# A change to a kernel

A Trainium2 kernel in raw Bass. Each change is traced through the code before it is run; then its result is given, and at the end why.

## The inputs

From the reference program:

~~~python
D_MODEL = 1024
BATCH = 1
SEQ = 256
DEPTH = 1
CHUNK = 64
Q_BLOCK = 128
MEM_LEN = 256
EPS = 1e-6
MLA_HEADS = 4
MLA_Q_RANK = 256
MLA_KV_RANK = 128
MLA_NOPE = 64
MLA_ROPE = 32
MLA_V = 128
ROPE_THETA = 10000.0
FOX_HEADS = 4
FOX_DIM = 64
CHK_HEADS = 4
CHK_DIM = 64
CHK_LEFT = 8
BAND = (CHK_LEFT + 1) * CHUNK
REL_MAX = 128
REL_SIZE = (CHUNK - 1) + REL_MAX + 1
A_WIDTH = MLA_HEADS * MLA_V
B_WIDTH = FOX_HEADS * FOX_DIM
C_WIDTH = CHK_HEADS * CHK_DIM
MIX_WIDTH = A_WIDTH + B_WIDTH + C_WIDTH
IN_SIZES = (MLA_Q_RANK, MLA_KV_RANK, MLA_ROPE,
            B_WIDTH, B_WIDTH, B_WIDTH, FOX_HEADS,
            C_WIDTH, C_WIDTH, C_WIDTH)
IN_WIDTH = sum(IN_SIZES)
IN_SPLIT_POINTS = tuple(int(v) for v in np.cumsum(IN_SIZES)[:-1])
CROSS_HEADS = 4
CROSS_DIM = 128
CROSS_WIDTH = CROSS_HEADS * CROSS_DIM
FFN_HIDDEN = ((-(-(8 * D_MODEL) // 3) + 255) // 256) * 256
DEPTH_2 = 2
N_EVEN = (DEPTH_2 + 1) // 2
N_ODD = DEPTH_2 // 2
GM_GROUPS = 4
GM_CH = D_MODEL // 8
def setup_inputs(seed=0):
    out = dict(first_inputs(seed))
    for name, value in second_inputs(seed + 1).items():
        if name != "x":
            out[name + "_2"] = value
    return out
def setup_inputs(seed=0):
    import zlib
    import numpy as np
    out = dict(_drawn_inputs(seed))
    spreads = {}
    factors = {'norm_cross': 8.0,
     'norm_mem': 6.01,
     'norm_mix_2': 5.898,
     'norm_ffn_2': 38.6,
     'ev_g_v_2': 41.723,
     'ev_b_s_2': 30.842,
     'ev_pool_scale_2': 22.169,
     'od_lam_q1_2': 64.0,
     'od_lam_k1_2': 64.0,
     'od_lam_q2_2': 131.375,
     'od_lam_k2_2': 7.397,
     'od_g_sub_2': 200.0,
     'final_norm_2': 22.5,
     'norm_ffn': 5.046}
    for name, (base, spread) in spreads.items():
        noise = np.random.default_rng([zlib.crc32(name.encode()), seed]).standard_normal(out[name].shape)
        drawn = base * np.exp(spread * noise) if base else spread * noise
        out[name] = jnp.asarray(drawn.astype(out[name].dtype))
    for name, factor in factors.items():
        out[name] = (out[name] * factor).astype(out[name].dtype)
    return out
~~~

## The kernel

This version passes the check below. Parts that the changes do not touch are left out, as marked.

~~~python
from contextlib import ExitStack
import numpy as np
import concourse.bass as bass
from concourse import mybir
P = 128
D = 1024
KT = D // P
T = 256
NB = T // P
EPS = 1e-6
NEG = -1e30
MLA_H, NOPE, ROPE, MLA_V = 4, 64, 32, 128
# ... lines 13 to 18 left out
SUB = 2.0 ** -40
SUB_MAX = 2.0 ** 26
# ... lines 21 to 35 left out
GROUP = 4
P_SLOTS = 4
CHOICE_TILES, GATE_TILES = 14, 12
# ... lines 39 to 51 left out
def _plan():
    order = [("win", i) for i in range(5)] + [("mla",), ("ck",), ("cv",), ("wo", 0), ("wo", 1), ("wcq",), ("wco",)]
    order += [("gu", i) for i in range(FT // 2)] + [("down", i) for i in range(6)]
    order += [("ev", 0), ("ev", 1), ("ev", 2), ("evs",), ("evo", 0), ("evo", 1)] + [("pq", 0, i) for i in range(4)]
    order += [("od", i) for i in range(6)] + [("odo", 0), ("odo", 1)] + [("pq", 1, i) for i in range(4)]
    return order
STREAM = _plan()
# ... lines 59 to 68 stand in the diff
SIZE |= {("win", i): KT * (WIN[i + 1] - WIN[i]) for i in range(5)}
def gate_steps(g):
# ... lines 71 to 75 left out
def program(nc, d, out):
    ctx = ExitStack()
    with ctx:
        def sb(name, n, dt=F32):
            return ctx.enter_context(nc.sbuf_tensor(name, [P, n], dt))
        sems = {}
        def sem(name):
            if name not in sems:
                sems[name] = ctx.enter_context(nc.semaphore(name))
            return sems[name]
        shared = (("HN", NB * D), ("HT", KT * T), ("ring", SLOTS * SLOT),
                  ("arena", T * NKEYS))
        with ExitStack() as whole_floats:
            hn_flat, ht_flat, ring, arena = [whole_floats.enter_context(nc.sbuf_tensor(name, [P, n], F32))[:, :] for name, n in shared]
        hn_r, ht_r, ring_r = [sb(f"{name}_rounded", n, F32R)[:, :] for name, n in shared[:3]]
        parts_at = 13600
# ... lines 92 to 95 left out
        HN = hn_flat.rearrange("p (b n) -> p b n", b=NB)
        HT = ht_flat.rearrange("p (k t) -> p k t", k=KT)
        X = sb("X", NB * D)[:, :].rearrange("p (b n) -> p b n", b=NB)
# ... lines 99 to 101 left out
        MOD = sb("MOD", 96)
        vec = sb("vec", 64)
# ... lines 104 to 107 left out
        ps = ctx.enter_context(nc.psum_tensor("ps", [P, 8, 512], F32))
        def col(name, i=0, n=None):
            a, w = COLS[name]
            return cols[:, a + i:a + i + (w if n is None else n)]
# ... lines 112 to 119 left out
        def r3(a, n):
            return a.rearrange("p (a b) -> p a b", a=n)
# ... lines 122 to 161 left out
        ffn.take(2 * FT * T)
        act_high, act_low = [r3(act_parts_r[:, i * FT * T:(i + 1) * FT * T], FT) for i in range(2)]
# ... lines 164 to 169 stand in the diff
        vg = r3(two.take(2 * 512), NB)
        vn = r3(two.take(2 * 512), NB)
        pl = r3(two.take(2 * 512), NB)
        bs_row = r3(two.take(4 * P), 4)
        pl_t = r3(two.take(4 * T), 4)
        ws_m = r3(two.take(4 * P), 4)
        diag_2 = two.take(D)
        bn = two.take(2 * 8)
# ... lines 178 to 192 left out
        do = r3(three.take(2 * D), NB)
# ... lines 194 to 197 left out
        diag_3 = three.take(D)
# ... lines 199 to 222 left out
        eps = small[:, 0:1]
# ... lines 224 to 233 left out
        newton = sb("newton", 32)
        def norm(src, dst, segs, junk=None):
            return dict(src=src, dst=dst, segs=segs, junk=junk or dst)
        whole = [(0, D)]
        NORMS = {
            "mix": norm(lambda b: X[:, b, :], lambda b: HN[:, b, :], whole),
            "mem": norm(lambda b: mem[:, b, :], lambda b: mem[:, b, :], whole,
                        lambda b: mem_t.rearrange("p k t -> p (k t)")[:, b * D:(b + 1) * D]),
            "lat": norm(lambda b: pa[:, b, 0:384], lambda b: lat_n[:, b, :], [(0, 256), (256, 384)]),
            "y": norm(lambda b: ymix[:, b, :], lambda b: HN[:, b, :], [(0, 512), (512, 768), (768, 1024)]),
# ... lines 244 to 258 left out
        ss, rms, rstd = stat[:, 0:76], stat[:, 76:152], stat[:, 152:228]
# ... lines 260 to 268 left out
        def unit_of(kind, b, g=0):
# ... lines 270 to 300 left out
            else:
# ... lines 302 to 306 left out
                u["scale"], u["dv"], u["mask"] = 0.125, 128, causal_3
                u["out"] = do[:, b, 2 * g * P:(2 * g + 2) * P]
# ... lines 309 to 315 stand in the diff
                u["no"] = n
                sbuf, pbuf, ptbuf = (s_buf3, p_buf3, pt_buf3) if u["kind"] == "diff" else (s_buf, p_buf, pt_buf)
# ... lines 318 to 321 left out
        released = {}
        def weights(name):
            s = chunk_no[name] % SLOTS
            return ring[:, s * SLOT:s * SLOT + SIZE.get(name, SLOT)]
# ... lines 326 to 330 left out
        def wait_weights(eng, name):
            i = chunk_no[name]
            eng.wait_ge(sem(f"arrived{i % SLOTS}"), 16 * (i // SLOTS + 1))
        def tile(name):
            return ps[:, tile_no[name] % 8, :]
        def wait_tile(eng, name):
            i = tile_no[name]
            eng.wait_ge(sem(f"filled{i % 8}"), i // 8 + 1)
            return tile(name)
        def drained(ins, name):
            ins.then_inc(sem(f"drained{tile_no[name] % 8}"), 1)
        def wait_drained(eng, name):
            i = tile_no[name]
            eng.wait_ge(sem(f"drained{i % 8}"), i // 8 + 1)
# ... lines 345 to 362 left out
        def mod(l, i):
            return MOD[:, 48 * l + 8 * i:48 * l + 8 * i + 8]
# ... lines 365 to 368 left out
        def _(pe):
            def claim(name):
                i = len(tile_no)
                tile_no[name] = i
                if i >= 8:
                    pe.wait_ge(sem(f"drained{i % 8}"), i // 8)
                return ps[:, i % 8, :]
            def publish(ins, name):
                ins.then_inc(sem(f"filled{tile_no[name] % 8}"), 1)
                return sem(f"filled{tile_no[name] % 8}"), tile_no[name] // 8 + 1
# ... lines 379 to 396 left out
            def rows_in_parts(name):
                pe.wait_ge(sem("ht_parts"), 8)
                w = parts(name)
                for b in range(NB):
                    t = claim((name, b))
# ... lines 402 to 413 stand in the diff
            def turned(chunk, name, src, w, n, norm=None):
                for i in range(n // 256):
                    t = claim((name, i))
                    for j in range(2):
                        for k in range(KT):
                            if norm is not None and i == j == k % 4 == 0:
                                for b in range(NB):
                                    wait_drained(pe, (norm, b, k))
# ... lines 422 to 424 left out
            def turn(norm, nk=KT):
                n = NORMS[norm]
                for b in range(NB):
                    pe.wait_ge(sem("normed"), NB * n["no"] + b + 1)
# ... lines 429 to 466 left out
            def attention(units):
                scores(units[0])
                scores(units[1])
                for i, u in enumerate(units):
                    turn_probs(u)
                    if i + 2 < len(units):
                        scores(units[i + 2])
                    values(u)
            def spread(name, diag, n=8):
                pe.wait_ge(sem("diag"), SPREADS[name] + 1)
                for i in range(0, n, 4):
                    t = claim(("spread", name, i))
                    for k in range(i, i + 4):
                        mm = pe.matmul(t[:, (k - i) * P:(k - i + 1) * P], ones, diag[:, k * P:(k + 1) * P], start=True, stop=True)
                    publish(mm, ("spread", name, i))
# ... lines 482 to 510 left out
            pe.wait_ge(sem("stored"), STORED["win"])
# ... lines 512 to 521 left out
            pe.wait_ge(sem("stored"), STORED["wcq"])
# ... lines 523 to 566 left out
                        pe.wait_ge(sem("stored"), STORED[f"pq_{l}_{h}"])
# ... lines 568 to 653 left out
            turn("mix_0")
            wait_weights(pe, ("ev", 0))
            turned(("ev", 0), ("ev", 0), HT, r3(weights(("ev", 0)), KT), 512, norm="mix_0")
            for i in (1, 2):
# ... lines 658 to 666 stand in the diff
                for j in range(2):
                    for s in range(NB):
# ... lines 669 to 692 stand in the diff
            rows(("od", 0), ("od", 0), HT, r3(weights(("od", 0)), KT), 512, norm="mix_1")
            for i in range(1, 6):
                rows_in_parts(("od", i))
            for a in range(2):
                pe.wait_ge(sem("roped"), 2 + a)
# ... lines 698 to 706 stand in the diff
            experts(1)
            pe.wait_ge(sem("diag"), SPREADS["end2"] + 1)
# ... lines 709 to 713 left out
        def _(act):
            own = [0]
            def step(ins):
                own[0] += 1
# ... lines 718 to 727 stand in the diff
                    for i, (lo, hi) in enumerate(n["segs"]):
                        step(act.activation(n["junk"](b)[:, lo:hi], n["src"](b)[:, lo:hi], ACT.Square, accum_out=ss[:, c + i:c + i + 1]))
                    settle()
                    for i, j, width in widths(n["segs"]):
                        ins = act.activation(rms[:, c + i:c + j], ss[:, c + i:c + j], ACT.Sqrt, bias=vec[:, 58:59] if name == "sub" else eps,
                                             scale=1.0 / width)
                        if j == ns:
                            ins.then_inc(sem("rooted"), 1)
                        else:
                            step(ins)
            scratch = list(unused)
            def load_table(func):
                step(act.activation(scratch.pop(), unit, func))
            def gain_second(name, g, shift):
                for i in range(0, KT, 4):
                    t = wait_tile(act, (name, 1, i))
                    for k in range(i, i + 4):
                        ins = act.activation(HT[:, k, P:2 * P], t[:, (k - i) * P:(k - i + 1) * P], ACT.Identity,
                                             bias=shift[:, k:k + 1], scale=g[:, k:k + 1])
# ... lines 747 to 753 left out
            def stored(name):
                last = name_of_last[0]
                i = tile_no[last]
                act.wait_ge(sem(f"drained{i % 8}"), i // 8 + 1)
                act.sem_inc(sem("stored"), 1)
            name_of_last = [None]
            def put(dst, name, func=ACT.Copy, src=None):
                store(dst, name, func, src)
                name_of_last[0] = name
            def high_part(name):
# ... lines 764 to 768 left out
                act.activation(weights_high(name), weights(name), ACT.Copy).then_inc(sem("weights_high"), 1)
# ... lines 770 to 775 left out
            def put_probs(u):
                for half in range(2):
                    put(u["pt"][:, 2 * half:2 * half + 2].rearrange("p m a q -> p (m a q)"), ("pt", u["no"], half))
# ... lines 779 to 793 stand in the diff
            for b in range(NB):
                put(pa[:, b, :], (("win", 0), b), src=lambda t: t[:, 0:416])
            i = tile_no[(("win", 0), 1)]
            act.wait_ge(sem(f"drained{i % 8}"), i // 8 + 1)
# ... lines 798 to 832 left out
            act.wait_ge(sem("y_ready"), 1)
# ... lines 834 to 844 left out
            for b in range(NB):
                put(cross_t[:, :, b * P:(b + 1) * P], ("cross_t", b, 0), src=lambda t: r3(t, 4))
                i = tile_no[("cross_t", b, 0)]
                act.wait_ge(sem(f"drained{i % 8}"), i // 8 + 1)
                act.sem_inc(sem("heads_turned"), 1)
            high_part(("gu", 1))
            root("ffn", "wco")
            for i in range(FT // 2):
# ... lines 853 to 855 left out
                t = tile_no[(("gu", i), 0)]
                act.wait_ge(sem(f"drained{t % 8}"), t // 8 + 1)
                act.sem_inc(sem("silu"), 1)
                high_part(IN_PARTS[i + 2])
# ... lines 860 to 866 stand in the diff
                for i in range(4):
                    for j in range(2):
                        h = 2 * i + j
                        put(pq_t[:, 2 * h:2 * h + 2].rearrange("p a t -> p (a t)"), ((("pq", l, i), j), 0))
# ... lines 871 to 873 left out
                def keep_scores(n):
                    act.wait_ge(sem("expert_scored"), l * TILES + n + 1)
                    dst = early[:, n] if n < CHOICE_TILES else meanwhile[:, n - CHOICE_TILES]
                    act.activation(dst, ps[:, 4 + n % 2, 0:T], ACT.Gelu).then_inc(sem("early_kept"), 1)
# ... lines 878 to 894 left out
                for n in range(1, EARLY + 1):
# ... lines 896 to 899 left out
                    if SPLIT_AT <= n < SPLIT_AT + KT:
                        k = n - SPLIT_AT
                        act.activation(ht_high[:, k], HT[:, k], ACT.Copy).then_inc(sem("ht_high"), 1)
                    if n == G2_AT + 2:
                        act.wait_ge(sem("g2_spread"), l + 1)
                        act.activation(g2_row, ps[:, 6:8, :].rearrange("p a n -> p (a n)"), ACT.Copy).then_inc(sem("g2_row"), 1)
                with act.Fori(0, LATE // 2) as i:
                    for a in range(2):
# ... lines 908 to 914 stand in the diff
            for b in range(NB):
# ... lines 916 to 936 stand in the diff
            high_part(("od", 1))
            for i in range(6):
# ... lines 939 to 951 left out
            for a, (name, dst) in enumerate((("dq_t", dq_t), ("dk_t", dk_t))):
                for b in range(NB):
                    for h in (0, 4):
                        put(dst[:, h:h + 4, b * P:(b + 1) * P], (name, b, h), src=lambda t: r3(t, 4))
# ... lines 956 to 968 stand in the diff
        def _(dve):
            own = [0]
            def step(ins):
                own[0] += 1
                ins.then_inc(sem("dve_steps"), 1)
            def settle(but=0):
                if own[0] > but:
                    dve.wait_ge(sem("dve_steps"), own[0] - but)
            def bc(a, n):
                return a.unsqueeze(2).to_broadcast([a.shape[0], a.shape[1], n])
            def minus_two_over_rms(name, b):
                n = NORMS[name]
                ns = len(n["segs"])
                dve.wait_ge(sem("rooted"), NB * n["no"] + b + 1)
                c = slice(n["col"] + b * ns, n["col"] + (b + 1) * ns)
                r = rstd[:, c]
                mean, sq = newton[:, 16 * b:16 * b + ns], newton[:, 16 * b + 8:16 * b + 8 + ns]
# ... lines 986 to 1006 left out
                    ins = dve.tensor_scalar(n["dst"](b)[:, lo:hi], n["src"](b)[:, lo:hi], r[:, i:i + 1], -0.5, ALU.mult, ALU.mult)
                    if i == ns - 1:
                        ins.then_inc(sem("normed"), 1)
                    else:
                        step(ins)
            def scale(name, blocks=range(NB)):
                for b in blocks:
                    scale_block(name, b)
            def gain(name, dst, g, shift=None, nk=KT):
                ins = None
                for b in range(NB if shift is None else 1):
                    for i in range(0, nk, 4):
                        j = min(i + 4, nk)
                        t = wait_tile(dve, (name, b, i))
                        if shift is None:
                            part = dst[:, i:j, b * P:(b + 1) * P]
                            ins = dve.tensor_tensor(part, r3(t[:, 0:(j - i) * P], j - i), bc(g[:, i:j], P), ALU.mult)
                        else:
                            for k in range(i, j):
                                ins = dve.tensor_scalar(dst[:, k, b * P:(b + 1) * P], t[:, (k - i) * P:(k - i + 1) * P], g[:, k:k + 1],
                                                        shift[:, k:k + 1], ALU.mult, ALU.add)
                                if k < j - 1:
                                    step(ins)
                        drained(ins, (name, b, i))
                wait_own_tile((name, b, i))
                settle()
                dve.sem_inc(sem("h_ready"), 1)
# ... lines 1034 to 1047 left out
            def wait_own_tile(name):
                i = tile_no[name]
                dve.wait_ge(sem(f"drained{i % 8}"), i // 8 + 1)
            def add_to_x(tiles, row=None, norm=None):
                for n, ((b, half), name) in enumerate(tiles):
                    t = wait_tile(dve, name)
                    part = X[:, b, half * 512:(half + 1) * 512]
                    if row is None:
                        drained(dve.tensor_tensor(part, part, t, ALU.add), name)
                    else:
                        tmp = hn_flat[:, (2 * b + half) * 512:(2 * b + half + 1) * 512]
                        drained(dve.tensor_tensor(tmp, t, row[:, half * 512:(half + 1) * 512], ALU.mult), name)
                        wait_own_tile(name)
                        step(dve.tensor_tensor(part, part, tmp, ALU.add))
                    if half == 1:
                        for tile_ in range(n + 1):
                            wait_own_tile(tiles[tile_][1])
                        settle()
                        dve.sem_inc(sem("x_ready"), 1)
                        if b == 0 and norm is not None:
                            scale_block(norm, 0)
            def soft(u):
                k = u["no"] % 3
                for half in range(2):
                    t = wait_tile(dve, ("s", u["no"], half))
                    dst = u["s"][:, 2 * half:2 * half + 2, :]
                    if u["mask"] is None:
                        ins = dve.tensor_scalar(dst, r3(t, 2), u["scale"], None, ALU.mult)
                    else:
# ... lines 1077 to 1080 left out
                        ins = dve.scalar_tensor_tensor(out=dst, in0=r3(t, 2), scalar=u["scale"], in1=mask, op0=ALU.mult, op1=ALU.add)
# ... lines 1082 to 1084 left out
            def weigh(u):
# ... lines 1086 to 1096 left out
                if u["kind"] in ("fox", "chk"):
                    dst = u["out"].rearrange("p (a b n) -> p b a n", a=2, b=2)
                    src = t[:, 0:n].rearrange("p (b a n) -> p b a n", a=2, b=2)
                    w = w.rearrange("p (b a) -> p b a", b=2).unsqueeze(3).to_broadcast([P, 2, 2, u["dv"]])
                else:
                    dst = r3(u["out"] if u["kind"] != "diff" else dtmp[:, k, :], 4)
                    src, w = r3(t[:, 0:n], 4), bc(w, u["dv"])
                drained(dve.tensor_tensor(dst, src, w, ALU.mult), ("o", u["no"]))
                if u["kind"] == "diff":
# ... lines 1106 to 1112 stand in the diff
                    if i + 2 < len(units):
# ... lines 1114 to 1119 stand in the diff
            def modulation(n):
                for b in range(ada_done[0], ada_done[0] + n):
                    dve.wait_ge(sem(f"ada_block{BUFFER[b]}_arrived"), 16 * (BUFFER[:b].count(BUFFER[b]) + 1))
                    if b == 0:
                        dve.wait_ge(sem("c_row"), 1)
                    x = ada_block[BUFFER[b]]
                    dve.tensor_tensor_reduce(out=x, in0=x, in1=c_row, scale=1.0, scalar=0.0, op0=ALU.mult, op1=ALU.add,
                                             accum_out=MOD[:, b:b + 1]).then_inc(sem("ada_block_read"), 1)
                ada_done[0] += n
            def add_ada_bias(l):
# ... lines 1130 to 1135 stand in the diff
                return gain_of(l, i)
            def diagonal(name, dst, v, n=8, factor=1.0):
                settle()
                dve.scalar_tensor_tensor(out=r3(dst[:, 0:n * P], n), in0=ident.unsqueeze(1).to_broadcast([P, n, P]), scalar=factor,
                                         in1=bc(v, P), op0=ALU.mult, op1=ALU.mult).then_inc(sem("diag"), 1)
# ... lines 1141 to 1148 left out
            dve.memset(eps, EPS).then_inc(sem("made"), 1)
# ... lines 1150 to 1161 left out
            dve.wait_ge(sem("stored"), STORED["pc"])
# ... lines 1163 to 1169 left out
            dve.wait_ge(sem("stored"), STORED["mla"])
# ... lines 1171 to 1195 left out
            dve.sem_inc(sem("y_ready"), 1)
# ... lines 1197 to 1205 left out
            dve.sem_inc(sem("cross_out"), 1)
# ... lines 1207 to 1213 left out
            for i in range(FT // 2):
                dve.wait_ge(sem("silu"), i + 1)
                t = wait_tile(dve, (("gu", i), 1))
                drained(dve.tensor_tensor(act_f[:, i % 2], r3(silu_g[:, i % 2], 2), r3(t, 2), ALU.mult), (("gu", i), 1))
                wait_own_tile((("gu", i), 1))
                pair = slice(2 * i, 2 * i + 2)
                step(dve.tensor_copy(act_high[:, pair], act_f[:, i % 2]))
                settle()
                dve.tensor_tensor(act_low[:, pair], act_f[:, i % 2], act_high[:, pair].bitcast(F32), ALU.subtract).then_inc(sem("act_ready"), 1)
# ... lines 1223 to 1251 stand in the diff
                gain(f"peer_{l}", HT, g, mod(l, 3))
                lo, hi = slice(0, 8), slice(8, 16)
# ... lines 1254 to 1273 left out
                        dve.wait_ge(sem("stored"), STORED[f"sc_{l}_{h}"])
# ... lines 1275 to 1458 left out
                for b in range(NB):
                    for half in range(2):
                        tmp = diag_3[:, half * 512:(half + 1) * 512]
                        settle()
                        step(dve.tensor_tensor(tmp, ps[:, 2 * b + half, :], g2_row[:, half * 512:(half + 1) * 512], ALU.mult))
                        settle()
                        part = X[:, b, half * 512:(half + 1) * 512]
# ... lines 1466 to 1481 stand in the diff
                settle()
                step(dve.bn_stats(vec[:, 48:54], vg[:, b, :]))
# ... lines 1484 to 1486 left out
            dve.sem_inc(sem("v_var"), 1)
            dve.wait_ge(sem("v_root"), 1)
            step(dve.reciprocal(bnv[:, :, 3:4], bnv[:, :, 2:3]))
            settle()
            for b in range(NB):
# ... lines 1492 to 1512 stand in the diff
            add_to_x([((b, i), (("evo", i), b)) for i in range(2) for b in range(NB)], diag_2, "peer_0")
            experts(0)
            g = mod_gain(col("norm_mix_2", 8, 8), 1, 1)
# ... lines 1516 to 1547 left out
            dve.sem_inc(sem("angles"), 1)
# ... lines 1549 to 1553 left out
            dve.sem_inc(sem("lam_in"), 1)
# ... lines 1555 to 1558 left out
                low_part(("od", i))
            dve.wait_ge(sem("lam_exp"), 1)
            step(dve.tensor_tensor(vec[:, 57:58], lam2[:, 1:2], lam2[:, 0:1], ALU.subtract))
# ... lines 1562 to 1567 stand in the diff
                for b in range(NB):
                    x = proj[:, b, a * D:(a + 1) * D].rearrange("p (m n) -> p m n", m=16)
# ... lines 1570 to 1573 left out
                settle()
                dve.sem_inc(sem("roped"), 1)
# ... lines 1576 to 1590 stand in the diff
            experts(1)
            dve.wait_ge(sem("end_spread"), 1)
            end_rows("end2", HN)
        @block.gpsimd
        def _(pool):
            for l in range(2):
                pool.wait_ge(sem("slots"), NB * (l + 1))
                for g in range(NG):
                    if g >= 2:
                        pool.wait_ge(sem("gates_made"), l * NG + g - 1)
                    t = g * GROUP + GROUP - 1
                    pool.tensor_scalar(hot[:, g % 2, 1, GROUP - 1, :], iota, slots_t[:, 1, t:t + 1], slots_t[:, 2, t:t + 1],
# ... lines 1603 to 1609 stand in the diff
            def load(i):
                name = STREAM[i]
                if i >= SLOTS:
                    s, v = released[STREAM[i - SLOTS]]
                    sp.wait_ge(s, v)
                sp.dma_start(weights(name), d["stream"][i, :, 0:SIZE.get(name, SLOT)]).then_inc(sem(f"arrived{i % SLOTS}"), 16)
            def load_experts(l):
# ... lines 1617 to 1619 left out
                def fetch_early(n):
                    if n >= P_SLOTS:
                        sp.wait_ge(sem("expert_scored"), base + n - P_SLOTS + 1)
                    sp.dma_start(pre_u[:, n % P_SLOTS], u[n]).then_inc(sem(f"early_u{n % P_SLOTS}_arrived"), 16)
                def fetch_u(s, src, free=None):
                    if free is not None:
                        sp.wait_ge(sem("expert_scored"), free)
# ... lines 1627 to 1685 left out
                    sp.wait_ge(sem("stored"), STORED["cv"])
                if BUFFER[b] in BUFFER[:b]:
                    sp.wait_ge(sem("ada_block_read"), max(a for a in range(b) if BUFFER[a] == BUFFER[b]) + 1)
# ... lines 1689 to 1693 left out
                    sp.wait_ge(sem("x_ready"), X_READY["end1"])
# ... lines 1695 to 1701 left out
                    sp.wait_ge(sem("x_ready"), X_READY["peer_0"])
                    load_keys(1)
                if name == ("ck",):
                    sp.wait_ge(sem("h_ready"), H_READY["mem"])
# ... lines 1706 to 1716 left out
                sp.wait_ge(sem("x_ready"), X_READY["end2"] - NB + b + 1)
                sp.dma_start(out[0, b * P:(b + 1) * P, :], HN[:, b, :]).then_inc(sem("written"), 16)
            sp.wait_ge(sem("written"), 16 * NB)
H_READY = {n: i + 1 for i, n in enumerate(("mix", "lat", "mem", "y", "cross", "ffn", "mix_0", "even_y", "peer_0", "mix_1", "sub", "peer_1"))}
X_READY = {n: NB * (i + 1) for i, n in enumerate(("wo", "wco", "down", "end1", "mix_0", "peer_0", "mix_1", "peer_1", "end2"))}
STORED = {n: i + 1 for i, n in enumerate(("pc", "win", "mla", "cv", "wcq", "vg", "ev", "g1_0", *(f"{n}_0_{i}" for i in range(HEADS8) for n in ("pq", "sc")),
                                          "od1", "od3", "od", "g1_1", *(f"{n}_1_{i}" for i in range(HEADS8) for n in ("pq", "sc"))))}
# ... lines 1724 to 1731 left out
    w_in, ckv, gu, down = m["w_in"][0], m["w_ckv"][0], m["w_gu"][0], m["w_down"][0]
    ev, od = m["ev_w_in_2"][0], m["od_w_in_2"][0]
# ... lines 1734 to 1819 left out
~~~

## The check

Each version is built for the chip and then run in the instruction-level simulator with its race detector on. The run must end, and the outputs must be finite and agree with the reference within bounds. A version can fail by a data race, a semaphore race, a deadlock, NaN or inf, wrong values, a read of memory that it has not written, or a refusal by the build. The simulator fills memory that was never written with NaN and refuses most reads of bytes that still belong to an earlier tile.

## Change 1, to the kernel above

~~~diff
--- before.py
+++ after.py
@@ -59,10 +59,9 @@
 WIN = (0, 416, 928, 1188, 1700, 1956)
 IN_PARTS = [("gu", i) for i in range(FT // 2)] + [("down", i) for i in range(6)] + [("od", i) for i in range(1, 6)]
 ADA_BLOCKS = 96
-BLOCKS_BEHIND = {("wcq",): 3, ("gu", 0): 6, ("gu", 1): 5, ("ev", 0): 4, ("ev", 1): 3, ("pool",): 11, ("evs",): 7, ("evo", 1): 11}
-BLOCKS_BEHIND |= {name: 3 for name in [("gu", i) for i in range(3, 11)] + [("down", 0), ("down", 1)]}
-BLOCKS_BEHIND |= {("down", i): 4 for i in range(2, 6)}
-BLOCKS_A = 64
+BLOCKS_BEHIND = {("wcq",): 3, ("gu", 0): 6, ("gu", 1): 5, ("ev", 0): 3, ("ev", 1): 3, ("pool",): 11, ("evs",): 9, ("evo", 1): 14}
+BLOCKS_BEHIND |= {name: 3 for name in [("gu", i) for i in range(3, 11)] + [("down", i) for i in range(6)]}
+BLOCKS_A = 59
 BUFFER = [b % 3 if b < BLOCKS_A else (b - BLOCKS_A) % 7 for b in range(ADA_BLOCKS)]
 assert sum(BLOCKS_BEHIND.values()) == ADA_BLOCKS
 SIZE = {("mla",): 2 * 384 + 768, ("evs",): 1024, ("down", 5): 2048}
@@ -164,6 +163,7 @@
         silu_g = r3(ffn.take(2 * 512), 2)
         diag_f = ffn.take(D)
         assert ffn.at <= parts_at
+        x_rows = r3(arena[:, parts_at:parts_at + 2 * D], NB)
         act_f = cross_k.rearrange("p (n a) t -> p n a t", n=2)
         two = Region()
         ug_t = r3(two.take(4 * T), 4)
@@ -309,7 +309,7 @@
             return u
         ATT = {"self": [unit_of(k, b) for k in ("mla", "fox", "chk") for b in range(NB)],
                "cross": [unit_of("cross", b) for b in range(NB)],
-               "diff": [unit_of("diff", b, g) for g in range(4) for b in range(NB)]}
+               "diff": [unit_of("diff", b, g) for b in range(NB) for g in range(4)]}
         n = 0
         for units in ATT.values():
             for u in units:
@@ -402,12 +402,14 @@
                     for k in range(KT):
                         mm = in_parts(t, [h[:, k, b * P:(b + 1) * P] for h in ht_parts], [p[:, k, :] for p in w], k == 0, k == KT - 1)
                     released[name] = publish(mm, (name, b))
-            def rows(chunk, name, src, w, n, nk=KT, norm=None):
+            def rows(chunk, name, src, w, n, nk=KT, norm=None, ready=None):
                 for b in range(NB):
                     t = claim((name, b))
                     for k in range(nk):
                         if norm is not None and k % 4 == 0:
                             wait_drained(pe, (norm, b, k))
+                        if ready is not None:
+                            ready(b, k)
                         mm = pe.matmul(t[:, 0:n], src[:, k, b * P:(b + 1) * P], w[:, k, :],
                                        start=(k == 0), stop=(k == nk - 1))
                     released[chunk] = publish(mm, (name, b))
@@ -658,9 +660,16 @@
                 wait_weights(pe, ("ev", i))
                 rows(("ev", i), ("ev", i), HT, r3(weights(("ev", i)), KT), 512)
             spread("b_s", diag_2, 4)
-            pe.wait_ge(sem("stored"), STORED["ev"])
+            spread("g1_0", hn_flat)
             wait_weights(pe, ("evs",))
             w = weights(("evs",))
+            pe.wait_ge(sem("spatial_in"), 1)
+            for b in range(NB):
+                t = claim(("spatial", b))
+                for g in range(4):
+                    mm = pe.matmul(t[:, g * P:(g + 1) * P], vn[:, b, g * P:(g + 1) * P], ws_m[:, g, :], start=True, stop=True)
+                publish(mm, ("spatial", b))
+            pe.wait_ge(sem("stored"), STORED["ev"])
             pe.wait_ge(sem("pool_mat"), 32)
             for g in range(0, 4, 2):
                 t = claim(("pool", g))
@@ -669,24 +678,21 @@
                         mm = pe.matmul(t[:, j * T:(j + 1) * T], pl[:, s, (g + j) * P:(g + j + 1) * P], pool_mat[:, s, g + j, :],
                                        start=(s == 0), stop=(s == NB - 1))
                 publish(mm, ("pool", g))
-            pe.wait_ge(sem("pooled"), 2)
             for g in range(0, 4, 2):
+                pe.wait_ge(sem("pooled"), g // 2 + 1)
                 t = claim(("mixed", g))
                 for j in range(2):
                     mm = pe.matmul(t[:, j * T:(j + 1) * T], w[:, 512 + (g + j) * P:512 + (g + j + 1) * P], pl_t[:, g + j, :],
                                    start=True, stop=True)
-                publish(mm, ("mixed", g))
-            pe.wait_ge(sem("spatial_in"), 1)
-            for b in range(NB):
-                t = claim(("spatial", b))
-                for g in range(4):
-                    mm = pe.matmul(t[:, g * P:(g + 1) * P], vn[:, b, g * P:(g + 1) * P], ws_m[:, g, :], start=True, stop=True)
-                released[("evs",)] = publish(mm, ("spatial", b))
-            pe.wait_ge(sem("h_ready"), H_READY["even_y"])
-            spread("g1_0", hn_flat)
+                released[("evs",)] = publish(mm, ("mixed", g))
+            def even_ready(b, k):
+                if k == 0:
+                    pe.wait_ge(sem("even_spatial"), b + 1)
+                if k in (4, 6):
+                    wait_drained(pe, ("mixed", k - 4))
             for i in range(2):
                 wait_weights(pe, ("evo", i))
-                rows(("evo", i), ("evo", i), HT, r3(weights(("evo", i)), KT), 512)
+                rows(("evo", i), ("evo", i), HT, r3(weights(("evo", i)), KT), 512, ready=None if i else even_ready)
             experts(0)
             turn("mix_1")
             wait_weights(pe, ("od", 0))
@@ -698,9 +704,9 @@
                 turn_heads(("dq_t", "dk_t")[a], dqk[:, a], P, 8)
             pe.wait_ge(sem("heads_turned"), 14)
             pe.wait_ge(sem("stored"), STORED["od"])
+            spread("g1_1", diag_3)
             attention(ATT["diff"])
             turn("sub")
-            spread("g1_1", diag_3)
             for i in range(2):
                 wait_weights(pe, ("odo", i))
                 rows(("odo", i), ("odo", i), HT, r3(weights(("odo", i)), KT), 512, norm=None if i else "sub")
@@ -718,10 +724,12 @@
                 ins.then_inc(sem("act_steps"), 1)
             def settle():
                 act.wait_ge(sem("act_steps"), own[0])
-            def root(name, x=None):
+            def root(name, x=None, arrived=None):
                 n = NORMS[name]
                 ns = len(n["segs"])
                 for b in range(NB):
+                    if arrived is not None:
+                        act.wait_ge(sem(f"{arrived}{b}"), 16)
                     if x is not None:
                         act.wait_ge(sem("x_ready"), X_READY[x] - NB + b + 1)
                     c = n["col"] + b * ns
@@ -779,15 +787,16 @@
                 i = tile_no[("pt", u["no"], 1)]
                 act.wait_ge(sem(f"drained{i % 8}"), i // 8 + 1)
                 act.sem_inc(sem("probs_turned"), 1)
-            def attention(units):
+            def attention(units, behind=lambda i: None):
                 soft(units[0])
                 for i, u in enumerate(units):
                     if i + 1 < len(units):
                         soft(units[i + 1])
                     put_probs(u)
+                    behind(i)
             act.wait_ge(sem("made"), 3)
-            act.wait_ge(sem("x_loaded"), 16)
-            root("mix")
+            load_table(ACT.Sqrt)
+            root("mix", arrived="x_loaded")
             act.wait_ge(sem("mem_loaded"), 16)
             root("mem")
             act.wait_ge(sem("consts"), 48)
@@ -860,7 +869,29 @@
             for c in range(2, 6):
                 high_part(("down", c))
             load_table(ACT.Sqrt)
-            root("end1", "down")
+            end, mix = NORMS["end1"]["col"], NORMS["mix_0"]["col"]
+            for b in range(NB):
+                act.wait_ge(sem("x_ready"), X_READY["down"] - NB + b + 1)
+                step(act.activation(HN[:, b, :], X[:, b, :], ACT.Square, accum_out=ss[:, end + b:end + b + 1]))
+                if b:
+                    act.wait_ge(sem("end_means"), 1)
+                    act.activation(newton[:, 8:10], newton[:, 0:2], ACT.Sqrt).then_inc(sem("end_rooted"), 1)
+                act.wait_ge(sem("x_rows"), b + 1)
+                settle()
+                act.activation(HN[:, b, :], x_rows[:, b, :], ACT.Square, accum_out=ss[:, mix + b:mix + b + 1]).then_inc(sem("end_squares"), 1)
+            act.wait_ge(sem("end_means"), 2)
+            act.activation(newton[:, 24:26], newton[:, 16:18], ACT.Sqrt).then_inc(sem("end_rooted"), 1)
+            act.sem_inc(sem("rooted"), 2 * NB)
+            sub = NORMS["sub"]
+            def sub_squares(b):
+                act.wait_ge(sem("y_ready"), 2 + b)
+                for i, (lo, hi) in enumerate(sub["segs"]):
+                    c = sub["col"] + 8 * b + i
+                    step(act.activation(HN[:, b, lo:hi], do[:, b, lo:hi], ACT.Square, accum_out=ss[:, c:c + 1]))
+            def sub_root(b):
+                c = slice(sub["col"] + 8 * b, sub["col"] + 8 * b + 8)
+                settle()
+                act.activation(rms[:, c], ss[:, c], ACT.Sqrt, bias=vec[:, 58:59], scale=1.0 / P).then_inc(sem("rooted"), 1)
             def experts(l):
                 root(f"peer_{l}", f"mix_{l}")
                 gain_second(f"peer_{l}", gain_of(l, 4), mod(l, 3))
@@ -908,7 +939,6 @@
                         act.wait_ge(sem("expert_scored"), i * 2 + (l * TILES + EARLY + a + 1))
                         act.activation(act_e[:, a, :], ps[:, 4 + a, 0:T], ACT.Gelu).then_inc(sem("expert_act"), 1)
                 load_table(ACT.Sqrt)
-            root("mix_0", "end1")
             gain_second("mix_0", gain_of(0, 1), mod(0, 0))
             for i in range(2):
                 put(ug_t[:, 2 * i:2 * i + 2].rearrange("p a t -> p (a t)"), (("ev", 0), i), ACT.Gelu)
@@ -916,21 +946,21 @@
                 put(vg[:, b, :], (("ev", 1), b), ACT.Gelu)
             stored("vg")
             load_table(ACT.Sqrt)
+            act.wait_ge(sem("v_var"), 1)
+            act.activation(bn.rearrange("p (b n) -> p b n", b=2)[:, :, 2:3], bn.rearrange("p (b n) -> p b n", b=2)[:, :, 1:2],
+                           ACT.Sqrt, bias=eps).then_inc(sem("v_root"), 1)
             for b in range(NB):
                 put(pl[:, b, :], (("ev", 2), b))
             put(bs_row.rearrange("p a b -> p (a b)"), ("spread", "b_s", 0))
             stored("ev")
+            for i in range(0, 8, 4):
+                put(diag_2[:, i * P:(i + 4) * P], ("spread", "g1_0", i))
+            stored("g1_0")
             for g in range(0, 4, 2):
                 put(pl_t[:, g:g + 2].rearrange("p a t -> p (a t)"), ("pool", g))
                 i = tile_no[("pool", g)]
                 act.wait_ge(sem(f"drained{i % 8}"), i // 8 + 1)
                 act.sem_inc(sem("pooled"), 1)
-            act.wait_ge(sem("v_var"), 1)
-            act.activation(bn.rearrange("p (b n) -> p b n", b=2)[:, :, 2:3], bn.rearrange("p (b n) -> p b n", b=2)[:, :, 1:2],
-                           ACT.Sqrt, bias=eps).then_inc(sem("v_root"), 1)
-            for i in range(0, 8, 4):
-                put(diag_2[:, i * P:(i + 4) * P], ("spread", "g1_0", i))
-            stored("g1_0")
             experts(0)
             root("mix_1", "peer_0")
             gain_second("mix_1", gain_of(1, 1), mod(1, 0))
@@ -956,13 +986,14 @@
                         i = tile_no[(name, b, h)]
                         act.wait_ge(sem(f"drained{i % 8}"), i // 8 + 1)
                         act.sem_inc(sem("heads_turned"), 1)
-            attention(ATT["diff"])
-            load_table(ACT.Sqrt)
-            act.wait_ge(sem("y_ready"), 2)
-            root("sub")
             for i in range(0, 8, 4):
                 put(rt3.rearrange("p a n -> p (a n)")[:, i * P:(i + 4) * P], ("spread", "g1_1", i))
             stored("g1_1")
+            attention(ATT["diff"], lambda i: sub_squares(0) if i == 4 else None)
+            load_table(ACT.Sqrt)
+            sub_root(0)
+            sub_squares(1)
+            sub_root(1)
             experts(1)
             root("end2", "peer_1")
         @block.vector
@@ -1106,7 +1137,7 @@
                     wait_own_tile(("o", u["no"]))
                     pair = dtmp[:, k, :].rearrange("p (m h n) -> p h m n", h=2, m=2)
                     step(dve.tensor_tensor(r3(u["out"], 2), pair[:, :, 0, :], pair[:, :, 1, :], ALU.add))
-            def attention(units):
+            def attention(units, behind=lambda i: None):
                 soft(units[0])
                 soft(units[1])
                 for i, u in enumerate(units):
@@ -1114,6 +1145,7 @@
                         dve.wait_ge(sem("probs"), u["no"] + 1)
                         soft(units[i + 2])
                     weigh(u)
+                    behind(i)
                 wait_own_tile(("o", units[-1]["no"]))
                 settle()
             ada_done = [0]
@@ -1130,6 +1162,7 @@
                 dve.wait_ge(sem("ada_block_read"), (48, ADA_BLOCKS)[l])
                 part = MOD[:, 48 * l:48 * l + 48]
                 step(dve.tensor_tensor(part, part, col("ada_b", 48 * l, 48), ALU.add))
+                settle()
             def mod_gain(g, l, i):
                 step(dve.scalar_tensor_tensor(out=gain_of(l, i), in0=mod(l, i), scalar=1.0, in1=g, op0=ALU.add, op1=ALU.mult))
                 settle()
@@ -1223,29 +1256,74 @@
                 modulation(1)
                 low_part(IN_PARTS[i + 2])
                 modulation(2)
-            diagonal("end1", diag_f, col("final_norm"), factor=-0.5)
+            diagonal("end1", diag_f, col("final_norm"))
             for c in range(5):
+                modulation(2)
                 if c + 2 < 6:
                     low_part(("down", c + 2))
-                modulation(4)
+                modulation(1)
             add_ada_bias(0)
-            add_to_x([((b, half), ("down", b, half)) for b in range(NB) for half in range(2)])
-            def end_rows(name, dst, tiles=None):
+            end, mix = NORMS["end1"]["col"], NORMS["mix_0"]["col"]
+            def end_add(b):
+                for half in range(2):
+                    t = wait_tile(dve, ("down", b, half))
+                    part = X[:, b, half * 512:(half + 1) * 512]
+                    drained(dve.tensor_tensor(part, part, t, ALU.add), ("down", b, half))
+                wait_own_tile(("down", b, 0))
+                wait_own_tile(("down", b, 1))
+                dve.sem_inc(sem("x_ready"), 1)
+            def end_times_row(b):
+                for half in range(2):
+                    c = slice(half * 512, (half + 1) * 512)
+                    t = wait_tile(dve, ("spread", "end1", 4 * half))
+                    ins = dve.tensor_tensor(x_rows[:, b, c], X[:, b, c], t, ALU.mult)
+                    if b:
+                        drained(ins, ("spread", "end1", 4 * half))
+                        wait_own_tile(("spread", "end1", 4 * half))
+                    else:
+                        step(ins)
+                settle()
+                dve.sem_inc(sem("x_rows"), 1)
+            def end_means(b):
+                m = newton[:, 16 * b:16 * b + 8]
+                dve.wait_ge(sem("end_squares"), b + 1)
+                step(dve.tensor_scalar(m[:, 0:1], ss[:, end + b:end + b + 1], 1.0 / D, EPS, ALU.mult, ALU.add))
+                settle()
+                step(dve.tensor_scalar(m[:, 2:3], m[:, 0:1], EPS, None, ALU.mult))
+                settle()
+                step(dve.scalar_tensor_tensor(out=m[:, 1:2], in0=ss[:, mix + b:mix + b + 1], scalar=1.0 / D, in1=m[:, 2:3], op0=ALU.mult, op1=ALU.add))
+                settle()
+                dve.sem_inc(sem("end_means"), 1)
+            def end_scale(b):
+                m, root_, r, sq = [newton[:, 16 * b + i:16 * b + i + 2] for i in (0, 8, 10, 12)]
+                dve.wait_ge(sem("end_rooted"), b + 1)
+                step(dve.reciprocal(r, root_))
+                settle()
+                step(dve.tensor_tensor(sq, r, r, ALU.mult))
+                settle()
+                step(dve.tensor_tensor(sq, sq, m, ALU.mult))
+                settle()
+                step(dve.scalar_tensor_tensor(out=r, in0=sq, scalar=-3.0, in1=r, op0=ALU.add, op1=ALU.mult))
+                settle()
+                dve.tensor_scalar(HN[:, b, :], x_rows[:, b, :], r[:, 1:2], -0.5, ALU.mult, ALU.mult).then_inc(sem("normed"), 1)
+            dve.sem_inc(sem("normed"), NB)
+            mix_gain = mod_gain(col("norm_mix_2", 0, 8), 0, 1)
+            end_add(0)
+            end_times_row(0)
+            end_add(1)
+            end_means(0)
+            end_times_row(1)
+            end_scale(0)
+            end_means(1)
+            end_scale(1)
+            def end_rows(name, dst):
                 for b in range(NB):
                     r = minus_two_over_rms(name, b)[2]
                     for half in range(2):
-                        t = ps[:, 6 + half, :] if tiles is None else wait_tile(dve, tiles[half])
                         c = slice(half * 512, (half + 1) * 512)
-                        ins = dve.scalar_tensor_tensor(out=dst[:, b, c], in0=X[:, b, c], scalar=r, in1=t, op0=ALU.mult, op1=ALU.mult)
-                        if b == NB - 1 and tiles is not None:
-                            drained(ins, tiles[half])
-                            wait_own_tile(tiles[half])
-                        else:
-                            step(ins)
+                        step(dve.scalar_tensor_tensor(out=dst[:, b, c], in0=X[:, b, c], scalar=r, in1=ps[:, 6 + half, :], op0=ALU.mult, op1=ALU.mult))
                     settle()
-                    dve.sem_inc(sem("normed"), 1)
                     dve.sem_inc(sem("x_ready"), 1)
-            end_rows("end1", X, [("spread", "end1", i) for i in (0, 4)])
             def experts(l):
                 g = mod_gain(col("norm_ffn_2", 8 * l, 8), l, 4)
                 scale(f"peer_{l}", [1])
@@ -1466,16 +1544,18 @@
                         step(dve.tensor_tensor(part, part, tmp, ALU.add))
                     settle()
                     dve.sem_inc(sem("x_ready"), 1)
-            g = mod_gain(col("norm_mix_2", 0, 8), 0, 1)
-            scale("mix_0")
-            gain("mix_0", HT, g, mod(0, 0))
-            modulation(14)
+            gain("mix_0", HT, mix_gain, mod(0, 0))
+            for b in range(NB):
+                step(dve.tensor_scalar(X[:, b, :], x_rows[:, b, :], newton[:, 16 * b + 10:16 * b + 11], -0.5, ALU.mult, ALU.mult))
+            settle()
+            dve.sem_inc(sem("x_ready"), NB)
             diagonal("b_s", diag_2, col("b_s"), 4)
+            diagonal("g1_0", hn_flat, mod(0, 2))
+            modulation(18)
             dve.wait_ge(sem("pool_mat"), 32)
             wait_weights(dve, ("evs",))
             w = weights(("evs",))
             step(dve.tensor_tensor(ws_m, r3(w[:, 0:512], 4), tri_2.unsqueeze(1).to_broadcast([P, 4, P]), ALU.mult))
-            modulation(4)
             dve.wait_ge(sem("stored"), STORED["vg"])
             bnv = bn.rearrange("p (b n) -> p b n", b=2)
             for b in range(NB):
@@ -1492,21 +1572,27 @@
                 step(dve.tensor_scalar(vn[:, b, :], vg[:, b, :], bnv[:, b, 0:1], bnv[:, b, 3:4], ALU.subtract, ALU.mult))
             settle()
             dve.sem_inc(sem("spatial_in"), 1)
+            ug_v = r3(vg.rearrange("p b n -> p (b n)"), 4)
+            step(dve.tensor_tensor(ug_v, ug_t, bc(col("g_v"), T), ALU.mult))
+            modulation(5)
+            dve.wait_ge(sem("stored"), STORED["ev"])
+            settle()
+            for b in range(NB):
+                part = ug_t[:, :, b * P:(b + 1) * P]
+                step(dve.tensor_tensor(part, part, bs_row, ALU.mult))
+            for b in range(NB):
+                c = slice(b * P, (b + 1) * P)
+                part = HT[:, 0:4, c]
+                t = wait_tile(dve, ("spatial", b))
+                drained(dve.tensor_tensor(part, r3(t, 4), ug_v[:, :, c], ALU.mult), ("spatial", b))
+                wait_own_tile(("spatial", b))
+                settle()
+                dve.tensor_tensor(part, part, ug_t[:, :, c], ALU.add).then_inc(sem("even_spatial"), 1)
             for g in range(0, 4, 2):
                 t = wait_tile(dve, ("mixed", g))
                 drained(dve.tensor_tensor(HT[:, 4 + g:6 + g, :], r3(t, 2), bc(col("pool_scale", g, 2), T), ALU.mult), ("mixed", g))
-            dve.wait_ge(sem("stored"), STORED["ev"])
-            for b in range(NB):
-                part = HT[:, 0:4, b * P:(b + 1) * P]
-                t = wait_tile(dve, ("spatial", b))
-                drained(dve.tensor_tensor(part, r3(t, 4), bc(col("g_v"), P), ALU.mult), ("spatial", b))
-                wait_own_tile(("spatial", b))
-                step(dve.tensor_tensor(part, part, bs_row, ALU.add))
-                settle()
-                step(dve.tensor_tensor(part, part, ug_t[:, :, b * P:(b + 1) * P], ALU.mult))
-            settle()
+            wait_own_tile(("mixed", 2))
             dve.sem_inc(sem("h_ready"), 1)
-            diagonal("g1_0", hn_flat, mod(0, 2))
             modulation(14)
             add_ada_bias(1)
             dve.wait_ge(sem("stored"), STORED["g1_0"])
@@ -1562,6 +1648,7 @@
             settle()
             for i in (2, 3):
                 step(dve.tensor_scalar(coef[:, i:i + 1], vec[:, 57:58], LAM_INIT, None, ALU.subtract))
+            diagonal("g1_1", diag_3, mod(1, 2))
             dve.wait_ge(sem("rotation"), 2)
             for a in range(2):
                 dve.wait_ge(sem("stored"), STORED[f"od{2 * a + 1}"])
@@ -1576,15 +1663,18 @@
                 if a == 0:
                     low_part(("od", 4))
                     low_part(("od", 5))
-            attention(ATT["diff"])
-            step(dve.tensor_scalar(do, do, SUB, SUB_MAX, ALU.mult, ALU.min))
-            settle()
-            step(dve.tensor_scalar(do, do, -SUB_MAX, None, ALU.max))
-            settle()
-            dve.sem_inc(sem("y_ready"), 1)
+            def bound_sub(i):
+                if i % 4 == 3:
+                    part = do[:, i // 4, :]
+                    settle()
+                    step(dve.tensor_scalar(part, part, SUB, SUB_MAX, ALU.mult, ALU.min))
+                    settle()
+                    step(dve.tensor_scalar(part, part, -SUB_MAX, None, ALU.max))
+                    settle()
+                    dve.sem_inc(sem("y_ready"), 1)
+            attention(ATT["diff"], bound_sub)
             scale("sub")
             gain("sub", HT, vec[:, 56:57].to_broadcast([P, 8]))
-            diagonal("g1_1", diag_3, mod(1, 2))
             dve.wait_ge(sem("stored"), STORED["g1_1"])
             add_to_x([((b, i), (("odo", i), b)) for i in range(2) for b in range(NB)],
                      rt3.rearrange("p a n -> p (a n)"), "peer_1")
@@ -1603,7 +1693,8 @@
                                        ALU.is_equal, ALU.mult).then_inc(sem("hot_last"), 1)
         @block.sync
         def _(sp):
-            sp.dma_start(X.rearrange("p b n -> p (b n)"), d["x"]).then_inc(sem("x_loaded"), 16)
+            for b in range(NB):
+                sp.dma_start(X[:, b, :], d["x"][:, b * D:(b + 1) * D]).then_inc(sem(f"x_loaded{b}"), 16)
             sp.dma_start(cols[:, :], d["cols"]).then_inc(sem("consts"), 16)
             sp.dma_start(ident, d["perm"][:, 0:P]).then_inc(sem("consts"), 16)
             sp.dma_start(iota, d["perm"][:, P:2 * P]).then_inc(sem("consts"), 16)
~~~

### Trace

1. Hunks in order.
- Tables: `BLOCKS_BEHIND`, `BLOCKS_A` 64→59.
- `x_rows`: arena 13600..15648.
- `ATT["diff"]`: b-major order.
- PE: `rows(ready=)`; spread g1_0 and the spatial tiles go before pool; `mixed` waits per `pooled`; `even_ready`; spread g1_1 precedes the diff attention.
- ACT: `x_loaded0/1`, an early table load, hand-written end1/mix_0 statistics (`end_means`, `end_rooted`, `end_squares`, `x_rows`), early `v_root`, sub squares inside attention.
- DVE: `end_*` functions, delayed write of X, modulation counts, reordered even mixing, `bound_sub`.
- SP: x loaded in two halves.

2. Block counts. Behind: 3+6+5=14, gu 3..10 add 24 (38), down 6×3 (56), ev0 3 (59), ev1 3 (62), pool 11 (73), evs 9 (82), evo1 14 (96). The assert holds and 59 falls on the ev0/ev1 boundary, as 64 did. DVE printed after end1: 18+5+14=37, so 59 before it. The old version had 64 before and 32 after, so the calls before the down loop give 44 in both; 44+15=59.

3. Does `modulation(2)` before `low_part` close a cycle? c=0 needs 46 blocks; those behind down2 end at 47, and `low_part(("down",2))` needs that chunk anyway. c=1 needs 49 of 50, c=3 needs 55 of 56. c=4 needs 58, behind ev0, when low parts through down5 are already made, so PE can finish and release slots. Buffer reuse: block 44 (buffer 2) waits for 41 to be read; 44 have been. No cycle.

4. End1 arithmetic. `diag_f` now has factor 1, so x_rows = X·g. m0 = ss/D+EPS, m2 = m0·EPS, m1 = ss_mix/D + EPS·m0. The mix norm of x_rows/√m0 is x_rows/√(mean(x_rows²)+EPS·m0), which is m1. `(sq-3)*r` gives −2/√m, and −0.5 restores the sign. Columns 0:2, 8:10, 10:12, 12:14 (+16 for b=1) do not overlap; column 2 is separate. X later uses column 16b+10, r for m0. Values agree.

5. End1 handshakes. ACT b=0: x_ready, square X, `x_rows`≥1, settle, square x_rows, `end_squares` 1. DVE: add 0, row 0, add 1, means 0 (squares≥1), row 1, scale 0 (`end_rooted`≥1). ACT b=1 waits only x_ready and `end_means`≥1 before rooting, then x_rows≥2. Last trip: means 1 needs squares 2, scale 1 needs rooted 2. Neither engine waits for something behind its own wait. HN[b] is squared into by ACT before `end_squares` b+1, and DVE writes it after.

6. Counters. `normed` gets +2 then 1+1; `rooted` gets 2*NB, covering end1 and mix_0. x_ready: down 6, then +NB=8 for end1, after the gain and the X writes. ACT has already read X by then. `mod_gain` settles before `normed`, so ACT's `gain_second` has its coefficients.

7. Who else holds arena 13600..15648? DVE writes after `wait_tile` on both ("down",0,·) tiles and on the end1 spread. All gu matmuls precede those; matmuls complete in program order per the Trainium skill's TensorE page. Whether weight parts of down5 lie there for block 1, and whether the spread follows all down matmuls, is in left-out lines. The printed takes of `two` reach 11264−free territory: 1024·4+512+1024+512+1024+16=7184, below 13600.

8. g1_0 diagonal into `hn_flat` moves earlier. It writes 8·128=1024 columns, HN[0] only. Does PE still read them for the mix_0 turn? `gain` waits tiles ("mix_0",0,0) and (…,4), so block 0 transposes are done; block 1 lies at 1024+.

9. ACT now waits `v_var` before draining ev2. Number tiles from the mix_0 turn: mix 0-3, ev0 4,5, ev1 6,7, ev2 8,9, b_s 10, g1_0 11,12, spatial 13,14, pool 15,16, mixed 17,18, evo 19-22. Spatial needs 5 and 6 drained, done before `stored("vg")`. `v_var` needs DVE modulation to 77, which needs the evs load; the claims of tiles 8,9 need only tiles 0,1 drained. Pool 16 needs tile 8, which ACT drains after `v_root`. Mixed 17 needs 9, 18 needs 10, evo 21 needs 13. It progresses.

10. Even mixing. (s·g_v+b)·u becomes s·(g_v·u)+b·u. `ug_v` overwrites vg after the settle before `spatial_in`; shape [P,4,256]. ug_t is scaled only after `settle()` behind the ug_v read and after stored ev. HT writes follow spatial tiles, after every ev matmul. The removed `h_ready` wait is replaced: k=0 waits `even_spatial` b+1, k=4 and 6 wait mixed 0 and 2, where HT 4:6 and 6:8 are first read. evs is released at mixed, its last PE reader; DVE's ws_m read ended before `spatial_in`. diag_2 is overwritten after g1_0 tiles are filled, hence after spread b_s.

11. Diff attention. Units 0..3 are b=0. `bound_sub(3)` settles, bounds do[0] and raises y_ready from 1 to 2; i=7 gives 3. ACT at i=4 waits 2: DVE's weigh(3) needs values(3), fed by put_probs(3), already issued, and scores(5), whose tiles DVE drains. No cycle. sub_squares columns are col+8b+i, eight per block; the root uses 1/128 with the same bias. Scale writes HN[b] after `rooted`. Square is a filler in every table set per the ScalarE page, so the exp set stays usable.

12. g1_1. STORED has g1_1 after od, and ACT stores it after od. ACT writes rt3 after the heads are turned, which follow `roped`, where DVE settled. Does `rt3` or `diag_3` share bytes with attention buffers or still-live od parts? Their neighbours are left out, so no overlap is shown. diag order b_s, g1_0, g1_1, end2 is kept.

13. Start. Each half waits its own x_loaded semaphore at 16; slices match `X[:, b, :]`. The extra `load_table` pops one more scratch column after `made`≥3; the length of `unused` is left out.

14. Weighing. No printed line yields a fault. The riskiest new access is the x_rows write over the parts area, closed for the gu operands by `wait_tile(dve, ("down", b, half))`; the earlier diag_3/rt3 writes rest on unseen layout. The forecast is a pass.

Verdict before the run: it passes the check (chance of passing: 72 in 100).

### Result

The version passed the check. It also gave the right result on a Trainium2 chip.

## Why change 1 passed

A near version failed with a data race:

~~~text
RaceCondition: Single-core race (core 0)
READ(MOD) without proper synchronization with prior op WRITE(MOD) which is DVE instruction #369, but this READ is only synchronized with DVE instructions through #362.
Prior Instruction I-8655 : DVE TensorTensor wait:S[ada_block_read]>=48 out=[dt.float32@MOD_set:[[96, 128], [1, 48]]] in=[dt.float32@MOD_set:[[96, 128], [1, 48]], dt.float32@cols_set+51:[[204, 128], [1, 48]]] op=AluOpType.add  update:S[dve_steps]++1
[cut]
~~~

From that version to this one:

~~~diff
--- before.py
+++ after.py
@@ -164,5 +164,5 @@
         diag_f = ffn.take(D)
         assert ffn.at <= parts_at
-        x_rows = r3(arena[:, 0:2 * D], NB)
+        x_rows = r3(arena[:, parts_at:parts_at + 2 * D], NB)
         act_f = cross_k.rearrange("p (n a) t -> p n a t", n=2)
         two = Region()
@@ -1163,4 +1163,5 @@
                 part = MOD[:, 48 * l:48 * l + 48]
                 step(dve.tensor_tensor(part, part, col("ada_b", 48 * l, 48), ALU.add))
+                settle()
             def mod_gain(g, l, i):
                 step(dve.scalar_tensor_tensor(out=gain_of(l, i), in0=mod(l, i), scalar=1.0, in1=g, op0=ALU.add, op1=ALU.mult))
~~~

The easiest place to break is the new early `mix_gain = mod_gain(col("norm_mix_2", 0, 8), 0, 1)`. Its first instruction reads `mod(l, i)`, which is MOD columns 8 to 15. `add_ada_bias(0)` writes MOD columns 0 to 47 just before it. Only `dve.sem_inc(sem("normed"), NB)`, the Python assignment to `end, mix` and function definitions lie between, and none of them waits for that write.

In the kernel before the change, `add_to_x` and its `settle()` stood between the bias add and the gain. The change replaces that call with `end_add` and puts `mod_gain` ahead of it. The `settle()` inside `mod_gain` comes after its read, so it is too late.

The near version lacks the `settle()` in `add_ada_bias`. Its message names the TensorTensor add on MOD, DVE instruction #369, and a read synchronized only through #362. The message does not print the reader; likely it is the `scalar_tensor_tensor` of `mod_gain`. The added line waits until `dve_steps` counts that add.

The rule is in the Trainium skill's VectorE page: queue order and the DRAIN do not make a read after a write on the same engine safe without a semaphore. The message applies the same rule. This version passed in the simulator and gave the right result on the chip.

The trace in hindsight. The forecast was right. It was decided by step 14, after steps 2 to 13 found no fault, but the decisive pair was never tested. Step 1 omits the new `settle()` in `add_ada_bias`. Step 6 checks the gain's output and not its MOD input.

Step 11 is false in "Square is a filler in every table set per the ScalarE page": the fillers that page names are relu, copy, identity and abs, and Square is not among them.

Steps 7, 12 and 13 rested partly on left-out lines: the layout around the parts area, the bytes of `rt3` and `diag_3`, and the length of `unused`. The pass settles those doubts for the simulator's checks.

To carry over. When a change moves a VectorE read up to just behind the write that feeds it, or removes a call between them, list the semaphore waits that stood in between and confirm that one still covers the write before the read.
